# A change to a kernel

A Trainium2 kernel in raw Bass. Each change is traced through the code before it is run; then its result is given, and at the end why.

## The inputs

From the reference program:

~~~python
D_MODEL = 1024
BATCH = 1
SEQ = 256
DEPTH = 2
N_MEM = 256
DN_HEADS = 4
DN_DK = 128
DN_DV = 128
DN_CONV = 4
DN_CHUNK = 64
SWA_HEADS = 8
SWA_KV_HEADS = 2
SWA_DH = 64
WINDOW = 128
XA_HEADS = 4
XA_DH = 128
D_FF = 2816
N_BRANCH = 3
BRANCH_W = 512
DEEPNORM_ALPHA = (2 * DEPTH) ** 0.25
DEEPNORM_BETA = (8 * DEPTH) ** -0.25
LN_EPS = 1e-5
RMS_EPS = 1e-6
NEG_INF = -1e30
IN_SPLITS = (DN_HEADS * DN_DK, DN_HEADS * DN_DK, DN_HEADS * DN_DV, DN_HEADS, DN_HEADS,
             DN_HEADS * DN_DV, SWA_HEADS * SWA_DH, SWA_KV_HEADS * SWA_DH, SWA_KV_HEADS * SWA_DH,
             XA_HEADS * XA_DH, N_BRANCH * D_MODEL)
D_IN = sum(IN_SPLITS)
VALUE_SEGMENTS = (2, 8)
GROUP_WIDTH = D_MODEL // 4
N_GROUPS = 5
MIX_WIDTH = N_GROUPS * GROUP_WIDTH
POOL_WINDOWS = (2, 4, 8, 16)
POOL_CH = GROUP_WIDTH // len(POOL_WINDOWS)
CONV_WIDTH = 31
SHORT_CONV_WIDTH = 3
DIFF_HEADS = 4
DIFF_HEAD_DIM = GROUP_WIDTH // (2 * DIFF_HEADS)
MEM_HEADS = 4
Q_BLOCK = 128
PEER_HEADS = 8
def setup_inputs(seed=0):
    out = dict(first_inputs(seed))
    for name, value in second_inputs(seed + 1).items():
        if name != "x":
            out[name + "_2"] = value
    return out
def setup_inputs(seed=0):
    import zlib
    import numpy as np
    out = dict(_drawn_inputs(seed))
    spreads = {}
    factors = {'mem': 4.434,
     'mem_ln_g': 8.0,
     'mem_ln_b': 8.0,
     'dn_a_log': 2.8,
     'dn_norm_w': 8.0,
     'swa_sinks': 8.0,
     'w_mem_kv': 3.291,
     'conv_ln_g_2': 5.393,
     'conv_ln_b_2': 5.619,
     'diff_qk_norm_2': 5.92,
     'diff_subln_2': 6.026,
     'mem_norm_2': 4.252,
     'mem_qk_norm_2': 4.002,
     'group_norm_2': 2.775,
     'norm_ffn_2': 7.8}
    for name, (base, spread) in spreads.items():
        noise = np.random.default_rng([zlib.crc32(name.encode()), seed]).standard_normal(out[name].shape)
        drawn = base * np.exp(spread * noise) if base else spread * noise
        out[name] = __import__('jax').numpy.asarray(drawn.astype(out[name].dtype))
    for name, factor in factors.items():
        out[name] = (out[name] * factor).astype(out[name].dtype)
    return out
~~~

## The kernel

This version passes the check below. Parts that the changes do not touch are left out, as marked.

~~~python
import math
from contextlib import ExitStack
import numpy as np
import concourse.bass as bass
from concourse import mybir
F32 = mybir.dt.float32
U32 = mybir.dt.uint32
ALU = mybir.AluOpType
ACT = mybir.ActivationFunctionType
AX = mybir.AxisListType
P = 128
D = 1024
# ... lines 13 to 15 left out
DEPTH = 2
F = 2816
FC = F // P
# ... lines 19 to 26 left out
BLOCKS = 16
SLAB = BLOCKS * P
RING = 3
BANKS = 3
GU_SLABS = FC
DOWN_SLABS = KC * FC // BLOCKS
MEM_SLABS = 4
WIN_SLABS = 25
GATES_FROM = 13
STREAM_BANK = [w % BANKS for w in range(GATES_FROM)] + [w % 2 for w in range(GATES_FROM, WIN_SLABS)]
# ... lines 37 to 50 stand in the diff
W_SLABS = GU_SLABS + DOWN_SLABS
W_X, W_Y = (0, 1, 7), (6, 5, 2)
W_ACC = {1: 0, 2: 1, 6: 3, 3: 4, 5: 6, 7: 5, 4: 2}
# ... lines 54 to 72 left out
    def __init__(self, sem, per_layer, before=0):
        self.sem, self.per_layer, self.before = sem, per_layer, before
    def at(self, layer, n):
        return layer * self.per_layer + (self.before + n)
class Steps:
    def __init__(self, eng, sem):
        self.eng, self.sem, self.n = eng, sem, 0
# ... lines 80 to 87 left out
    def sig(name, per_layer, before=0):
        return Signal(sem(name), per_layer, before)
    def in_turn(name, *counts):
        one, at, all_ = sem(name), 0, sum(counts)
# ... lines 92 to 97 left out
def first_block(nc, stack, bank, x_tok, x_in, x_rows, stream, wba, params, mem_rows, mem_ln, ln_rows, consts):
    sem, sig, in_turn = signals_of(nc, stack)
    with ExitStack() as ctx:
        def sb(name, *shape):
            return ctx.enter_context(nc.sbuf_tensor(name, [P, *shape], F32))
        stat = bank[7]
        x = sb("x", KC, T)
        ring = sb("ring", RING, BLOCKS, P)
# ... lines 106 to 117 left out
        mem_n = sb("mem_n", KC, T)
# ... lines 119 to 134 left out
        kmem = sb("kmem", HEADS, T)
        vmem = sb("vmem", TT, HEADS * P)
# ... lines 137 to 185 left out
        slab_loaded = [sig(f"slab_loaded{k}", 16 * (SLABS // RING)) for k in range(RING)]
        slab_done = sig("slab_done", SLABS, RING)
# ... lines 188 to 191 left out
        t_ready = sig("t_ready", 2 * W_SLABS)
# ... lines 193 to 204 left out
        mem_evac = sig("mem_evac", 4)
# ... lines 206 to 246 left out
        def sync(sp, during_last):
            sp.sem_inc(slab_done.sem, RING)
            def fetch(n):
                sp.wait_ge(slab_done.sem, n + 1)
                sp.dma_start(ring[:, n % RING].rearrange("p b n -> p (b n)"),
                             stream[n]).then_inc(slab_loaded[n % RING].sem, 16)
            sp.dma_start(x[:, :, :], x_in).then_inc(x_loaded, 16)
            for n in range(RING):
                fetch(n)
            sp.dma_start(y, mem_rows).then_inc(mem_loaded, 16)
            sp.dma_start(memln[:, :], mem_ln).then_inc(mem_loaded, 16)
            sp.dma_start(cst[:, :], consts).then_inc(in_loaded, 16)
            sp.dma_start(prm_all[:, :, :], params).then_inc(in_loaded, 16)
            sp.dma_start(wba_all[:, :, :], wba).then_inc(in_loaded, 16)
# ... lines 261 to 270 stand in the diff
            def slab(l, s):
                pe.wait_ge(slab_loaded[s % RING].sem, slab_loaded[s % RING].at(l, 16 * (s // RING + 1)))
                return ring[:, s % RING]
            def two_tiles(out, w, rhs):
                for half in range(2):
                    for k in range(KC):
                        last = mm(out[:, half * T:half * T + T], w[:, half * KC + k, :], rhs[:, k, :],
                                  start=(k == 0), stop=(k == KC - 1))
                return last
            def x_waits(l, n, tt):
                pe.wait_ge(x_dve.sem, x_dve.at(l, 2 * n + tt + 1))
                pe.wait_ge(x_act.sem, x_act.at(l, 2 * n + tt + 1))
            def to_channels(l, n, tt, src):
                of_memory = l == 0 and n < 0
                b = LN_BANK
                pe.wait_ge(z_dve.sem, z_dve.at(l, 2 * n + tt + 1))
                if not of_memory:
                    pe.wait_ge(z_act.sem, z_act.at(l, 2 * n + tt + 1))
                for c in range(KC):
                    last = nc.tensor.transpose(bank[b + c // 4][:, (c % 4) * P:(c % 4) * P + P],
                                               src[:, tt, c * P:c * P + P], c_("ident"))
                last.then_inc(zT_done.sem, 1)
            def by_rows(l, n, lhs, chunks, at, ready):
                slabs = chunks // 2
# ... lines 295 to 301 left out
                for w in range(slabs - LAST):
                    slab(l, at + w)
# ... lines 304 to 309 left out
                tail = range(slabs - LAST, slabs)
                for w in tail:
                    slab(l, at + w)
# ... lines 313 to 326 left out
                if l < DEPTH - 1 or n < 2:
                    to_channels(l, n, 0, y)
                for w in tail[1:]:
                    for r in range(2):
                        last = part(w, r, 1, 1)
                    last.then_inc(slab_done.sem, 1)
# ... lines 333 to 338 stand in the diff
                    w, out = slab(l, at + j), bank[W_X[j % BANKS]]
                    free(j)
                    for at_k, lo in ((0, 0), (KC // 2, P)):
                        for k in range(KC // 2):
                            mm(out[:, lo:lo + P], w[:, at_k + k, :], x[:, at_k + k, 0:P], start=(k == 0), stop=(k == KC // 2 - 1))
                def both_tiles(j):
                    w, out_x, out_y = ring[:, (at + j) % RING], bank[W_X[j % BANKS]], bank[W_Y[j % BANKS]]
                    free(j)
                    pe.wait_ge(t_ready.sem, t_ready.at(l, f * W_SLABS + j + 1))
# ... lines 348 to 365 left out
                if not first:
                    x_waits(l, n, 0)
                first_tile(0)
                first_tile(1)
                if not first:
                    to_channels(l, n, 1, y)
                first_tile(2)
                if not first:
                    x_waits(l, n, 1)
                for j in range(GU_SLABS):
# ... lines 376 to 378 left out
                    if first and j == GU_SLABS // 2:
                        pe.wait_ge(in_loaded, IN_ALL)
                        to_channels(0, -1, 0, y)
                    if first and j == GU_SLABS // 2 + 1:
                        x_waits(0, -1, 0)
                        to_channels(0, -1, 1, y)
                if first:
                    x_waits(0, -1, 1)
                def product(w, i):
                    pair = ring[:, (at + GU_SLABS + w) % RING].rearrange("p b n -> p (b n)")
# ... lines 389 to 395 left out
                    elif i == 4:
                        lhs, rhs = hi[:, P:T], weight_sum(GU_SLABS + w, 4)
                    else:
                        q = {5: 1, 6: 2, 7: 3}[i]
                        lhs, rhs = hidden_sums(w, q)[:, w % 2, :], weight_sum(GU_SLABS + w, q)
                    return mm(bank[W_ACC[i]][:, :], lhs, rhs, start=(w == 0), stop=(w == DOWN_SLABS - 1))
                def down_ready(w):
                    slab(l, at + GU_SLABS + w)
                    pe.wait_ge(hs_ready.sem, hs_ready.at(l, 6 * f + w // 2 + 1))
                    pe.wait_ge(t_ready.sem, t_ready.at(l, f * W_SLABS + GU_SLABS + w + 1))
                pe.wait_ge(gu_summed.sem, gu_summed.at(l, f * FC + GU_SLABS - 1))
                for w in range(DOWN_SLABS - LAST):
# ... lines 408 to 413 left out
                    if w == 0:
                        pe.wait_ge(gu_summed.sem, gu_summed.at(l, f * FC + GU_SLABS))
                    product(w, 1)
                    product(w, 5).then_inc(slab_done.sem, 1)
                tail = range(DOWN_SLABS - LAST, DOWN_SLABS)
# ... lines 419 to 439 left out
                to_channels(l, 2 * f, 0, y)
            def ffn(l, f, at):
                for j in range(GU_SLABS):
                    w = slab(l, at + j)
                    out = bank[j % BANKS]
                    if j > 0:
                        pe.wait_ge(hid_ready.sem, hid_ready.at(l, f * FC + j - BANKS + 1))
                        two_tiles(out, w, x).then_inc(slab_done.sem, 1)
                    else:
                        n = 2 * f - 1
                        for tt in range(TT):
                            if tt == 1:
                                to_channels(l, n, 1, y)
                            x_waits(l, n, tt)
                            for half in range(2):
                                for k in range(KC):
                                    last = mm(out[:, half * T + tt * P:half * T + tt * P + P], w[:, half * KC + k, :],
                                              x[:, k, tt * P:tt * P + P], start=(k == 0), stop=(k == KC - 1))
                        last.then_inc(slab_done.sem, 1)
                    during_last(pe, j)
# ... lines 460 to 481 stand in the diff
                x_waits(l, 0, 1)
                pe.wait_ge(in_loaded, IN_ALL)
                wba_sb = wba_all[:, l].rearrange("p (k n) -> p k n", k=KC)
# ... lines 485 to 489 left out
                def project(w):
                    weights = slab(l, WIN_AT + w)
                    out = bank[STREAM_BANK[w]]
                    if w < BANKS:
                        pe.wait_ge(mem_evac.sem, mem_evac.at(l, 4))
                    else:
                        pe.wait_ge(stream_free[STREAM_BANK[w]].sem, stream_free[STREAM_BANK[w]].at(l, STREAM_USE[w]))
                    if w != 12:
                        two_tiles(out, weights, x).then_inc(slab_done.sem, 1)
# ... lines 499 to 554 left out
                def gate_half(i):
                    w = GATES_FROM + i // 2
                    out = bank[STREAM_BANK[w]][:, i % 2 * T:i % 2 * T + T]
                    if i % 2 == 0:
                        slab(l, WIN_AT + w)
# ... lines 560 to 586 left out
                def xa_scores_of(h):
# ... lines 588 to 591 left out
                    for qt in range(TT):
                        last = mm(bank[ATT[h % 2]][:, qt * T:qt * T + T], xaq[:, h, qt * P:qt * P + P],
                                  kmem[:, h, :], start=True, stop=True)
                    last.then_inc(xa_scores.sem, 1)
                def xa_transposes(h):
# ... lines 597 to 600 left out
                    for b in range(4):
                        qt, mt = b // 2, b % 2
                        last = nc.tensor.transpose(bank[ATT[h % 2]][:, b * P:b * P + P],
                                                   prob[:, (2 * h + qt) * T + mt * P:(2 * h + qt) * T + mt * P + P],
# ... lines 605 to 615 left out
                def sw_scores_of(h):
                    i, kv = h % 4, h // 4
# ... lines 618 to 635 left out
                def sw_output(pair):
                    pe.wait_ge(sw_tc.sem, sw_tc.at(l, 6))
                    for i in (2 * pair, 2 * pair + 1):
                        out = bank[ATT[pair]]
                        for qt in range(TT):
                            at = (i % 2) * T + qt * P
                            terms = [(kv, kt, 3 * (i + 4 * kv) + (0 if qt == 0 else 1 + kt))
                                     for kv in range(2) for kt in range(qt + 1)]
                            for n, (kv, kt, b) in enumerate(terms):
                                last = mm(out[:, at:at + P], vz[:, kt, kv, :], probT[:, b, :],
# ... lines 646 to 760 left out
                for r in range(3 * KC):
                    if r % 4 == 0:
                        w4 = slab(l, BR_AT + r // 4)
# ... lines 764 to 769 left out
                    if r % 4 == 3:
                        last.then_inc(slab_done.sem, 1)
                def merged_ready(k):
# ... lines 773 to 781 stand in the diff
                step.did(fn(eps[:, 2:3], eps[:, 0:1], ACT.Sqrt))
                step.join()
            def root(l, n, tt):
# ... lines 785 to 791 left out
            def by_channel(l, n, tt, dst, gain, shift):
                act.wait_ge(zT_done.sem, zT_done.at(l, 2 * n + tt + 1))
                for c in range(KC // 2, KC):
                    last = fn(dst[:, c, tt * P:tt * P + P], bank[LN_BANK + 1][:, (c % 4) * P:(c % 4) * P + P], ACT.Identity,
                              bias=shift[:, c:c + 1], scale=gain[:, c:c + 1])
                last.then_inc(x_act.sem, 1)
            def norm_params(l, n):
                act.wait_ge(in_loaded, IN_ALL)
                return (prm_all[:, l, LN_G + n * KC:LN_G + n * KC + KC], prm_all[:, l, LN_B + n * KC:LN_B + n * KC + KC])
            def rows_of_gain(l, n):
                act.dma_start(gb, ln_rows[3 * l + n]).then_inc(gb_loaded.sem, 16)
            def ffn_by_seven(l, f, at):
                for j in range(GU_SLABS):
                    act.wait_ge(slab_done.sem, slab_done.at(l, at + j + 1))
                    fn(outputs_of(j)[:, 7, :], bank[W_X[j % BANKS]][:, 0:P], ACT.Copy).then_inc(p1_copied.sem, 1)
                    act.wait_ge(gu_summed.sem, gu_summed.at(l, f * FC + j + 1))
                    fn(silu_sb[:, j % BANKS, :].rearrange("p (a t) -> p a t", a=TT), outputs_of(j)[:, 0:4:2, :],
                       ACT.Silu).then_inc(silu_ready.sem, 1)
                    if l == 0 and f == 0 and j == MEM_STATS_AT:
                        for tt in range(TT):
                            root(0, -1, tt)
                    if l == 0 and f == 0 and 0 <= j - GU_SLABS // 2 < TT:
                        act.wait_ge(mem_loaded, 32)
                        by_channel(0, -1, j - GU_SLABS // 2, mem_n, memln[:, 0:KC], memln[:, KC:2 * KC])
                    if j == GB_AT:
                        act.wait_ge(x_tok_ready.sem, x_tok_ready.at(l, 4 * f))
                        rows_of_gain(l, 2 * f)
                act.wait_ge(acc_done.sem, acc_done.at(l, ACC_AT[2 * f] + 1))
                fn(p1_sum, bank[W_ACC[1]][:, :], ACT.Copy).then_inc(p1_copied.sem, 1)
                root_table()
            def ffn(l, f, at):
                for j in range(GU_SLABS):
                    act.wait_ge(slab_done.sem, slab_done.at(l, at + j + 1))
                    fn(silu_sb[:, j % BANKS, :], bank[j % BANKS][:, 0:T], ACT.Silu).then_inc(silu_ready.sem, 1)
                    during_last(act, j)
                    if j == GB_AT:
# ... lines 828 to 849 stand in the diff
                fn(tiny[:, 0, :].rearrange("p (t n) -> p t n", t=TT), ba[:, :, 0:HEADS],
                   ACT.Sigmoid).then_inc(beta_ready.sem, 1)
                step.did(fn(tiny[:, 2, :], tiny[:, 1, :], ACT.Abs))
# ... lines 853 to 865 left out
                for w in range(6):
# ... lines 867 to 869 left out
                    evac_done(fn(pad[:, w % 3, :, CONV_TAPS - 1:], src[:, :].rearrange("p (a t) -> p a t", a=2),
                                 ACT.Copy), w)
# ... lines 872 to 897 left out
                for dst, at in ((xaq, 8), (swq, 10)):
                    for w in (at, at + 1):
                        evac_done(fn(dst[:, 2 * (w - at):2 * (w - at) + 2, :].rearrange("p h t -> p (h t)"),
                                     projected(w)[:, :], ACT.Copy), w)
                src = projected(12)
                for kv in range(2):
                    rows = slice(kv * SW_DH, (kv + 1) * SW_DH)
                    step.did(fn(kz[rows, kv, :], src[rows, 0:T], ACT.Copy))
                for kv in range(2):
                    cols = slice(kv * SW_DH, (kv + 1) * SW_DH)
                    last = fn(vz[:, :, kv, cols],
                              src[:, T:2 * T].rearrange("p (t c) -> p t c", t=TT)[:, :, cols], ACT.Copy)
                    if kv == 0:
                        step.did(last)
                evac_done(last, 12)
                def gate_raw(w):
                    r = 2 * (w - GATES_FROM)
                    evac_done(fn(gates[:, r:r + 2, :].rearrange("p r t -> p (r t)"), projected(w)[:, :], ACT.Copy), w)
                def copy_left(lev):
                    for tt in range(TT):
                        act.wait_ge(lq_done.sem, lq_done.at(l, 2 * lev + tt + 1))
                        fn(Q[:, tt].rearrange("p h c -> p (h c)"), bank[3 + tt][:, :],
                           ACT.Copy).then_inc(lq_copied.sem, 1)
# ... lines 921 to 927 left out
                def xa_copy(h):
                    act.wait_ge(xa_t.sem, xa_t.at(l, h + 1))
                    fn(probT[:, 4 * h:4 * h + 4, :].rearrange("p b q -> p (b q)"), bank[ATT[h % 2]][:, :],
                       ACT.Copy).then_inc(xa_tc.sem, 1)
                def xa_branch(pair):
                    act.wait_ge(xa_o.sem, xa_o.at(l, pair + 1))
                    fn(o_xa[:, 2 * pair:2 * pair + 2, :].rearrange("p h t -> p (h t)"), bank[ATT[pair]][:, :],
                       ACT.Copy).then_inc(xa_br.sem, 1)
                def copy_o(tt):
                    act.wait_ge(o_done.sem, o_done.at(l, tt + 1))
                    fn(o_dn[:, :, tt * P:tt * P + P], bank[5][:, :].rearrange("p (h c) -> p h c", h=HEADS),
                       ACT.Copy).then_inc(o_copied.sem, 1)
                def sw_copy(grp):
                    act.wait_ge(sw_t.sem, sw_t.at(l, grp + 1))
                    fn(probT[:, 4 * grp:4 * grp + 4, :].rearrange("p b q -> p (b q)"), bank[ATT[grp % 2]][:, :],
                       ACT.Copy).then_inc(sw_tc.sem, 1)
                def sw_branch(pair):
                    act.wait_ge(sw_o.sem, sw_o.at(l, pair + 1))
                    fn(o_sw[:, 2 * pair:2 * pair + 2, :].rearrange("p h t -> p (h t)"), bank[ATT[pair]][:, :],
                       ACT.Copy).then_inc(sw_br.sem, 1)
# ... lines 948 to 973 left out
                for tt in range(TT):
                    act.wait_ge(uw_done.sem, uw_done.at(l, tt + 1))
                    fn(u_sb[:, tt].rearrange("p h c -> p (h c)"), bank[3 + tt][:, :],
                       ACT.Copy).then_inc(u_copied.sem, 1)
# ... lines 978 to 1017 left out
                gate_sigmoid(6)
                gate_raw(24)
                gate_sigmoid(7)
# ... lines 1021 to 1034 stand in the diff
            def half_sums(tt, half):
                part = slice(half * HALF, half * HALF + HALF)
                step.join()
# ... lines 1038 to 1068 left out
            def by_channel(l, n, tt, dst, gain, shift):
                dve.wait_ge(zT_done.sem, zT_done.at(l, 2 * n + tt + 1))
                for c in range(KC // 2):
                    last = v.tensor_scalar(dst[:, c, tt * P:tt * P + P], bank[LN_BANK][:, c * P:c * P + P], gain[:, c:c + 1],
                                           shift[:, c:c + 1], ALU.mult, ALU.add)
                last.then_inc(x_dve.sem, 1)
            def weight_sums(l, f, at, i):
                slab = at + i
                loaded = slab_loaded[slab % RING]
                dve.wait_ge(loaded.sem, loaded.at(l, 16 * (slab // RING + 1)))
                if i >= 3:
                    dve.wait_ge(slab_done.sem, slab_done.at(l, slab - 2))
                w = ring[:, slab % RING].rearrange("p b n -> p (b n)")
                b11, b_1, b_2, b22 = (w[:, n * HALF:n * HALF + HALF] for n in range(4))
                b12, b21 = (b_2, b_1) if i < GU_SLABS else (b_1, b_2)
                t1, t2, t3, t4 = (weight_sum(i, q) for q in range(1, 5))
                step.did(v.tensor_tensor(t1, b12, b11, ALU.subtract))
                step.did(v.tensor_tensor(t3, b22, b12, ALU.subtract))
                dve.wait_ge(step.sem, step.n - 1)
                step.did(v.tensor_tensor(t2, b22, t1, ALU.subtract))
                step.join()
                v.tensor_tensor(t4, b21, t2, ALU.subtract).then_inc(t_ready.sem, 1)
# ... lines 1091 to 1119 left out
            def ffn_by_seven(l, f, at):
                if l == 0 and f == 0:
                    weight_sums(l, f, at, 0)
                x_sums(l, f)
                weight_sums(l, f, at, 1)
                for j in range(GU_SLABS):
                    r, out_x, out_y = outputs_of(j), bank[W_X[j % BANKS]], bank[W_Y[j % BANKS]]
# ... lines 1127 to 1137 left out
                    weight_sums(l, f, at, j + 2)
# ... lines 1139 to 1141 left out
                    if j % 4 == 3 or j == GU_SLABS - 1:
# ... lines 1143 to 1145 left out
                for i in range(GU_SLABS + 2, W_SLABS):
                    weight_sums(l, f, at, i)
            def norm_by_seven(l, n, end, before_last=None):
# ... lines 1149 to 1153 left out
                def part(of, tt, half):
                    return of[:, tt, half * HALF:half * HALF + HALF]
# ... lines 1156 to 1184 left out
                by_channel(l, n, 0, x, gain, shift)
# ... lines 1186 to 1192 left out
                by_channel(l, n, 1, x, gain, shift)
            def norm(l, n, end, before_last=None):
                dve.wait_ge(in_loaded, IN_ALL)
                gain = prm_all[:, l, LN_G + n * KC:LN_G + n * KC + KC]
                shift = prm_all[:, l, LN_B + n * KC:LN_B + n * KC + KC]
                residual(l, n, 0, 0, end)
                residual(l, n, 0, 1, end)
                scale_tile(l, n, 0)
                if l == DEPTH - 1 and n == 2:
                    last_rows(0)
                residual(l, n, 1, 0, end)
                if l < DEPTH - 1 or n < 2:
                    by_channel(l, n, 0, x, gain, shift)
                residual(l, n, 1, 1, end)
                scale_tile(l, n, 1)
                if before_last is not None:
                    before_last()
                if l < DEPTH - 1 or n < 2:
                    by_channel(l, n, 1, x, gain, shift)
                else:
                    last_rows(1)
# ... lines 1214 to 1220 left out
            def ffn(l, f, at):
                for j in range(GU_SLABS):
                    dve.wait_ge(silu_ready.sem, silu_ready.at(l, f * FC + j + 1))
                    v.scalar_tensor_tensor(hidden[:, j, :], silu_sb[:, j % BANKS, :], 0.5, bank[j % BANKS][:, T:2 * T], ALU.mult,
                                           ALU.mult).then_inc(hid_ready.sem, 1)
                    during_last(dve, j)
            def memory_norm(j):
# ... lines 1228 to 1236 left out
                if 0 <= j - GU_SLABS // 2 < TT:
                    by_channel(0, -1, j - GU_SLABS // 2, mem_n, memln[:, 0:KC], memln[:, KC:2 * KC])
# ... lines 1239 to 1242 left out
            step.did(v.memset(eps[:, 0:1], LN_EPS))
            step.did(v.memset(eps[:, 1:2], RMS_EPS))
            step.join()
# ... lines 1246 to 1253 stand in the diff
                                prm[:, DT_BIAS:DT_BIAS + HEADS].unsqueeze(1).broadcast_to([P, TT, HEADS]),
                                ALU.add).then_inc(a_shifted.sem, 1)
                dve.wait_ge(a_exp.sem, a_exp.at(l, 1))
# ... lines 1257 to 1376 left out
                def level_step(lev):
# ... lines 1378 to 1380 left out
                    for tt in range(TT):
# ... lines 1382 to 1384 left out
                        for m, b in ((X, dx), (Y, dy)):
                            if m is X and lev == len(LEVELS) - 1:
                                continue
                            flat = m[:, tt].rearrange("p h c -> p (h c)")
                            last = v.tensor_tensor(flat, flat, bank[b][:, :], ALU.subtract)
# ... lines 1390 to 1488 left out
                for r in range(3 * KC):
# ... lines 1490 to 1495 left out
                    if n > 0:
# ... lines 1497 to 1499 left out
                            step.did(last)
                            step.join()
                        else:
# ... lines 1503 to 1514 stand in the diff
            for l in range(DEPTH):
                for n in range(3):
                    pool.wait_ge(gb_loaded.sem, gb_loaded.at(l, 16 * (n + 1)))
# ... lines 1518 to 1547 left out
OUT2_SLABS = OUT2_BLOCKS // BLOCKS
# ... lines 1549 to 1593 left out
def second_block(nc, stack, bank, x_tok, stream, params, mem_rows, consts, keys, ffn_rows, peer_uv, out, rows_by_dve, rows_by_pool,
                 first_ident):
    sem, sig, in_turn = signals_of(nc, stack, "b_")
    with ExitStack() as ctx:
        def sb(name, *shape, dt=F32):
            return ctx.enter_context(nc.sbuf_tensor(name, [P, *shape], dt))
# ... lines 1600 to 1626 left out
        ring = sb("ring2", RING2, BLOCKS, P)
# ... lines 1628 to 1680 left out
        slab_done = sig("slab_done", SLABS2, RING2)
# ... lines 1682 to 1738 left out
        def fetch(sp, n):
            sp.wait_ge(slab_done.sem, n + 1)
            sp.dma_start(ring[:, n % RING2].rearrange("p b n -> p (b n)"),
                         stream[n // SLABS2 * (SLABS2 + 1) + n % SLABS2]).then_inc(slab_loaded[n % RING2], 16)
        def early_loads(sp, i):
            if i == 0:
                sp.sem_inc(slab_done.sem, RING2)
                sp.dma_start(tok, mem_rows).then_inc(mem_loaded, 16)
            elif i == 1:
                sp.dma_start(prm[:, :], params[0]).then_inc(prm_loaded.sem, 16)
            elif i == 2:
                sp.dma_start(cst[:, :], consts).then_inc(in_loaded, 16)
            else:
                fetch(sp, i - 3)
        def sync(sp):
            for n in range(RING2, DEPTH * SLABS2):
                if n % SLABS2 == S_DQ:
                    sp.wait_ge(u_used.sem, u_used.at(n // SLABS2 - 1, GATHERS - 2))
                fetch(sp, n)
                if n % SLABS2 == S_OUT:
                    l = n // SLABS2
                    sp.wait_ge(slab_done.sem, slab_done.at(l, S_DV + 1))
                    sp.dma_start(wq0.rearrange("p b n -> p (b n)"),
                                 stream[l * (SLABS2 + 1) + QUERY0_SLAB]).then_inc(wq0_loaded, 16)
            for tt in range(TT):
                for half in range(2):
                    sp.wait_ge(x_done.sem, x_done.at(DEPTH - 1, 2 * tt + half + 1))
                    part = slice(half * HALF, half * HALF + HALF)
                    sp.dma_start(out[tt, :, part], x_tok[:, tt, part]).then_inc(stored, 16)
            sp.wait_ge(stored, 16 * 2 * TT)
# ... lines 1769 to 1779 left out
        def tensor(pe):
            mm = nc.tensor.matmul
            tr = nc.tensor.transpose
            def slab(l, s):
                n = l * SLABS2 + s
                pe.wait_ge(slab_loaded[n % RING2], 16 * (n // RING2 + 1))
                return ring[:, n % RING2]
            def to_channels(l, n, tt):
                b = t_banks(l, n, tt)
                if n == 0:
                    pe.wait_ge(xz_dve.sem, xz_dve.at(l, tt + 1))
                    pe.wait_ge(xz_act.sem, xz_act.at(l, tt + 1))
                else:
                    pe.wait_ge(tok_ready.sem, tok_ready.at(l, tt + 1))
                for c in range(KC):
                    last = tr(bank[b[c // 4]][:, (c % 4) * P:(c % 4) * P + P], tok[:, tt, c * P:c * P + P], c_("ident"))
                last.then_inc(t_done.sem, 1)
# ... lines 1797 to 1799 left out
            def two_tiles(out_, w, rhs):
                for half in range(2):
                    for k in range(KC):
                        last = mm(out_[:, half * T:half * T + T], w[:, half * KC + k, :], rhs[:, k, :],
                                  start=(k == 0), stop=(k == KC - 1))
                return last
# ... lines 1806 to 1817 left out
            for l in range(DEPTH):
                def project(u):
# ... lines 1820 to 1825 left out
                    two_tiles(bank[u % MIX_BANKS], slab(l, u), src).then_inc(slab_done.sem, 1)
# ... lines 1827 to 2111 left out
        def scalar(act, step):
# ... lines 2113 to 2127 left out
            def over_root(l, tt):
                act.wait_ge(r_ready.sem, r_ready.at(l, tt + 1))
                fn(tok[:, tt, HALF:D], x_tok[:, tt, HALF:D], ACT.Copy, scale=ss[:, tt, 2:3]).then_inc(xz_act.sem, 1)
            def by_channel(l, n, tt):
                act.wait_ge(t_done.sem, t_done.at(l, 2 * n + tt + 1))
                b = t_banks(l, n, tt)[1]
                if n == 0:
                    for c in range(4, KC):
                        last = fn(xn[:, c, tt * P:tt * P + P], bank[b][:, (c - 4) * P:(c - 4) * P + P], ACT.Copy,
                                  scale=prm[:, M_NORM + c:M_NORM + c + 1])
                else:
                    last = fn(xn[:, 4:8, tt * P:tt * P + P], bank[b][:, :].rearrange("p (c t) -> p c t", c=4), ACT.Copy)
                last.then_inc(xn_act.sem, 1)
            for l in range(DEPTH):
# ... lines 2142 to 2207 left out
                for h in range(DF_HEADS):
                    act.wait_ge(dt_done.sem, dt_done.at(l, h + 1))
                    fn(dT[:, 4 * h:4 * h + 4, :].rearrange("p b q -> p (b q)"), bank[3 + h][:, :],
                       ACT.Copy).then_inc(dt_copied.sem, 1)
# ... lines 2212 to 2225 left out
                fn(cat[:, 4:6, :].rearrange("p c t -> p (c t)"), bank[2][:, :], ACT.Copy).then_inc(do_copied.sem, 1)
# ... lines 2227 to 2234 left out
                for h in range(MA_HEADS):
                    act.wait_ge(mt_done.sem, mt_done.at(l, h + 1))
                    fn(mT[:, 4 * h:4 * h + 4, :].rearrange("p b q -> p (b q)"), bank[3 + h][:, :],
                       ACT.Copy).then_inc(mt_copied.sem, 1)
# ... lines 2239 to 2264 left out
                def query(h):
                    act.wait_ge(slab_done.sem, slab_done.at(l, S_WQ + h + 1))
                    fn(qall[:, h].rearrange("p j t -> p (j t)"), bank[h % BANKS][:, :], ACT.Copy).then_inc(wq_copied.sem, 1)
# ... lines 2268 to 2327 left out
        def vector(dve, step):
# ... lines 2329 to 2338 left out
            def by_channel(l, n, tt):
                dve.wait_ge(t_done.sem, t_done.at(l, 2 * n + tt + 1))
                b = t_banks(l, n, tt)[0]
                if n == 0:
                    for c in range(4):
                        last = v.tensor_scalar(xn[:, c, tt * P:tt * P + P], bank[b][:, c * P:c * P + P],
                                               prm[:, M_NORM + c:M_NORM + c + 1], None, ALU.mult)
                else:
                    last = v.tensor_copy(xn[:, 0:4, tt * P:tt * P + P], bank[b][:, :].rearrange("p (c t) -> p c t", c=4))
                last.then_inc(xn_dve.sem, 1)
# ... lines 2349 to 2353 left out
            for l in range(DEPTH):
# ... lines 2355 to 2596 left out
                by_channel(l, 1, 1)
# ... lines 2598 to 2613 left out
                if l < DEPTH - 1:
                    dve.wait_ge(prm_loaded.sem, prm_loaded.at(l + 1, 16))
                    by_channel(l + 1, 0, 0)
# ... lines 2617 to 2656 left out
def tiles_of(w):
    k, n = w.shape
    return w.reshape(k // P, P, n // P, P).transpose(2, 1, 0, 3)
def rows_of(w):
    k, n = w.shape
    return w.reshape(k // (2 * P), 2, P, n).transpose(0, 2, 1, 3).reshape(k // (2 * P), P, BLOCKS, P)
def by_partition(v):
    return np.asarray(v).reshape(-1, P).T
# ... lines 2665 to 2683 stand in the diff
        order += [3336 + n * D + j * P + np.arange(P) for j in range(KC) for n in range(3)]
        put(l, WIN_AT, tiles_of(w[:, np.concatenate(order)]))
# ... lines 2686 to 2692 stand in the diff
    for l in range(DEPTH):
        conv = np.asarray(a["dn_conv_w"][l]).reshape(CONV_TAPS, 3, HEADS, P)[:, [1, 0, 2]]
        cols = [by_partition(a["ln_g"][l]), by_partition(a["ln_b"][l]),
                conv.transpose(3, 1, 2, 0).reshape(P, 3 * HEADS * CONV_TAPS), by_partition(a["dn_norm_w"][l])]
        cols += [np.broadcast_to(np.asarray(a[n][l]), (P, len(a[n][l]))) for n in ("dn_a_log", "dn_dt_bias", "swa_sinks")]
        out.append(np.concatenate(cols, axis=1))
    return np.stack(out, axis=1)
def shape_constants():
# ... lines 2701 to 2710 left out
    return np.concatenate([np.asarray(m[n], np.float32) for n in CONSTS] + [(s < CHUNK).astype(np.float32),
                                                                          (s >= CHUNK).astype(np.float32)], axis=1)
def first_arrays(a):
    ba = np.asarray(a["w_in"])[:, :, 1536:1544].reshape(DEPTH, KC, P, 8).transpose(2, 0, 1, 3).reshape(P, DEPTH, 64)
    chan = lambda m: np.ascontiguousarray(np.asarray(m)[0].reshape(T, KC, P).transpose(2, 1, 0))
    by_token = lambda m: np.ascontiguousarray(np.asarray(m)[0].reshape(TT, P, D).transpose(1, 0, 2))
    ln = np.stack([np.asarray(a["ln_g"]), np.asarray(a["ln_b"])], axis=2).reshape(3 * DEPTH, 1, 2, D)
# ... lines 2718 to 2724 left out
def slab_stream_2(a):
    slabs = np.empty((DEPTH, SLABS2 + 1, P, BLOCKS, P), np.float32)
    def two_tiles(w):
        return tiles_of(w).transpose(1, 0, 2, 3).reshape(P, BLOCKS, P)
    def by_chunk(w):
        return w.reshape(KC, P, GROUP).transpose(1, 0, 2).reshape(P, BLOCKS, P)
    for l in range(DEPTH):
        w = np.asarray(a["w_in_2"][l])
        kv = np.asarray(a["w_mem_kv_2"][l])
        at = {S_POOL: 0, S_CONV: 256, S_GATE: 512, S_DQ: 768, S_DK: 1024, S_H: 1536, S_BG: 1792, S_CG: 2048, S_UM: 2304}
        for s, c in at.items():
            slabs[l, s] = two_tiles(w[:, c:c + GROUP])
        slabs[l, S_DV] = by_chunk(w[:, 1280:1536])
        slabs[l, S_MEMK] = two_tiles(kv[:, 0:GROUP])
        slabs[l, S_MEMV] = by_chunk(kv[:, GROUP:])
        slabs[l, S_OUT:S_OUT + OUT2_SLABS] = rows_of(np.asarray(a["w_out_2"][l]))[list(OUT_ORDER)]
        wq = tiles_of(np.asarray(a["peer_wq_2"][l])).transpose(1, 0, 2, 3).reshape(P, PEER_HEADS, BLOCKS, P)
        slabs[l, QUERY0_SLAB] = wq[:, 0]
        slabs[l, S_WQ + 1:SLABS2] = wq.transpose(1, 0, 2, 3)[1:]
    return slabs.reshape(DEPTH * (SLABS2 + 1), P, SLAB)
def layer_params_2(a):
    out = np.zeros((DEPTH, P, M_COLS), np.float32)
    for l in range(DEPTH):
        o = out[l]
        for at, name in ((M_NORM, "norm_mix_2"), (M_MEM, "mem_norm_2"), (M_PSCALE, "pool_scale_2"),
                         (M_CG, "conv_ln_g_2"), (M_CB, "conv_ln_b_2"), (M_GROUP, "group_norm_2")):
            cols = by_partition(a[name][l])
            o[:, at:at + cols.shape[1]] = cols
        for at, name, taps in ((M_DW, "conv_dw_2", TAPS), (M_SW, "sconv_w_2", S_TAPS)):
            o[:, at:at + GT * taps] = np.asarray(a[name][l]).reshape(taps, GT, P).transpose(2, 1, 0).reshape(P, GT * taps)
        for at, g in ((M_DQ, a["diff_qk_norm_2"][l][0]), (M_DK, a["diff_qk_norm_2"][l][1]), (M_SUB, a["diff_subln_2"][l]),
                      (M_MQ, a["mem_qk_norm_2"][l][0]), (M_MK, a["mem_qk_norm_2"][l][1])):
            g = np.asarray(g)
# ... lines 2758 to 2760 left out
        o[:, M_LP:M_LP + 4 * DF_DH] = np.asarray(a["diff_lambda_2"][l]).reshape(1, -1)
        for w in range(4):
            i, half = w // 2, 64 * (w % 2)
            at = M_POOLW + i * P + half
            o[half:half + 64, at:at + 64] = np.asarray(a["pool_w_2"][l][w])
        o[:, M_PW:M_PW + GT * GT * P] = tiles_of(np.asarray(a["conv_pw_2"][l])).transpose(1, 0, 2, 3).reshape(P, -1)
    return out
def shape_constants_2():
    s, c = np.arange(P)[:, None], np.arange(P)[None, :]
    cols = [s == c, np.full((P, P), 1 / GROUP), (s // 32 == c // 32) / 32, (s // 64 == c // 64) / 64]
    q, k = np.arange(T).reshape(TT, P).T[:, None, :, None], np.arange(T)[None, None, None, :]
    slopes = 2.0 ** (-8.0 * np.arange(1, DF_HEADS + 1) / DF_HEADS)
    cols.append((-slopes[None, :, None, None] * np.abs(q - k)).reshape(P, -1))
# ... lines 2774 to 2778 left out
    return np.concatenate([np.asarray(m, np.float32) for m in cols], axis=1)
def second_arrays(a):
    return {
        "stream_2": slab_stream_2(a), "params_2": layer_params_2(a),
        "mem_rows_2": np.asarray(a["mem_2"])[0].reshape(TT, P, D).transpose(1, 0, 2),
        "keys_2": np.asarray(a["peer_subkeys_2"]).transpose(0, 4, 1, 2, 3).reshape(DEPTH, P, 2 * PEER_HEADS * KEYS),
        "ffn_rows_2": np.broadcast_to(np.asarray(a["norm_ffn_2"])[:, None, :], (DEPTH, P, D)),
        "consts_2": shape_constants_2(),
        "table_uv": np.concatenate([np.asarray(a["peer_u_2"]), np.asarray(a["peer_v_2"])], axis=2).reshape(DEPTH * EXPERTS, 2 * D),
    }
def build_program(nc, ap):
    with ExitStack() as ctx:
        bank = [ctx.enter_context(nc.psum_tensor(f"bank{i}", [P, 512], F32)) for i in range(8)]
# ... lines 2792 to 2801 left out
        def _(sp):
            f_sync(sp, early_loads)
            s_sync(sp)
# ... lines 2805 to 2834 left out
~~~

## The check

Each version is built for the chip and then run in the instruction-level simulator with its race detector on. The run must end, and the outputs must be finite and agree with the reference within bounds. A version can fail by a data race, a semaphore race, a deadlock, NaN or inf, wrong values, a read of memory that it has not written, or a refusal by the build. The simulator fills memory that was never written with NaN and refuses most reads of bytes that still belong to an earlier tile.

## Change 1, to the kernel above

~~~diff
--- before.py
+++ after.py
@@ -37,14 +37,17 @@
 STREAM_USE = [STREAM_BANK[:w].count(STREAM_BANK[w]) for w in range(WIN_SLABS)]
 BR_SLABS = 6
 OUT_SLABS = 4
-FFN1_AT = 0
-MEM_AT = FFN1_AT + GU_SLABS + DOWN_SLABS
+FFN1_AT = (0, 2)
+MEM_AT = GU_SLABS + DOWN_SLABS
 WIN_AT = MEM_AT + MEM_SLABS
 BR_AT = WIN_AT + WIN_SLABS
 OUT_AT = BR_AT + BR_SLABS
-FFN2_AT = OUT_AT + OUT_SLABS
+FFN2_AT = (OUT_AT + OUT_SLABS + 1, OUT_AT + OUT_SLABS)
 MEM_STATS_AT, GB_AT = 4, 12
-SLABS = FFN2_AT + GU_SLABS + DOWN_SLABS
+SLABS = OUT_AT + OUT_SLABS + GU_SLABS + DOWN_SLABS
+K_AHEAD_AT = (OUT_AT + OUT_SLABS, SLABS + 1)
+K_AHEAD_BANK = 7
+V_BANKS = ((2, 0), (1, 0))
 assert SLABS % RING == 0
 LAST = 3
 HALF = 512
@@ -261,10 +264,10 @@
             sp.dma_start(x_tok[:, :, :], x_rows).then_inc(in_loaded, 16)
             for n in range(RING, DEPTH * SLABS):
                 fetch(n)
-                early = n - ((DEPTH - 1) * SLABS + FFN2_AT + 6)
+                early = n - ((DEPTH - 1) * SLABS + FFN2_AT[DEPTH - 1] + 6)
                 if 0 <= early < EARLY_LOADS:
                     if early == 0:
-                        sp.wait_ge(slab_done.sem, slab_done.at(DEPTH - 1, FFN2_AT))
+                        sp.wait_ge(slab_done.sem, slab_done.at(DEPTH - 1, FFN2_AT[DEPTH - 1]))
                     during_last(sp, early)
         def tensor(pe, during_last):
             mm = nc.tensor.matmul
@@ -333,6 +336,8 @@
             def ffn_by_seven(l, f, at):
                 n, first = 2 * f - 1, l == 0 and f == 0
                 def free(j):
+                    if j == W_X.index(K_AHEAD_BANK) and not first:
+                        pe.wait_ge(mem_evac.sem, mem_evac.at(1, 1 if l == 0 else 2))
                     if j >= BANKS:
                         pe.wait_ge(gu_summed.sem, gu_summed.at(l, f * FC + j - BANKS + 1))
                 def first_tile(j):
@@ -460,22 +465,28 @@
                 def ready(k):
                     pe.wait_ge(hid_ready.sem, hid_ready.at(l, f * FC + k + 1))
                 by_rows(l, 2 * f, hidden, FC, at + GU_SLABS, ready)
+            def next_keys(s):
+                two_tiles(bank[K_AHEAD_BANK], slab(0, K_AHEAD_AT[s]), mem_n).then_inc(slab_done.sem, 1)
             pe.wait_ge(x_loaded, 16)
             for l in range(DEPTH):
-                ffn_by_seven(l, 0, FFN1_AT)
+                ffn_by_seven(l, 0, FFN1_AT[l])
+                if l == 0:
+                    for s in range(2):
+                        w = slab(l, MEM_AT + s)
+                        two_tiles(bank[s], w, mem_n).then_inc(slab_done.sem, 1)
+                        if s == 0:
+                            x_waits(l, 0, 0)
+                            to_channels(l, 0, 1, y)
+                    pe.wait_ge(mem_evac.sem, mem_evac.at(l, 1))
                 for s in range(2):
-                    w = slab(l, MEM_AT + s)
-                    two_tiles(bank[s], w, mem_n).then_inc(slab_done.sem, 1)
-                    if s == 0:
+                    if l > 0 and s == 1:
                         x_waits(l, 0, 0)
                         to_channels(l, 0, 1, y)
-                pe.wait_ge(mem_evac.sem, mem_evac.at(l, 1))
-                for s in range(2):
                     w = slab(l, MEM_AT + 2 + s)
                     for kk in range(4):
                         k = 4 * s + kk
                         for mt in range(TT):
-                            last = mm(bank[2 if mt == 0 else 0][:, :], mem_n[:, k, mt * P:mt * P + P],
+                            last = mm(bank[V_BANKS[l][mt]][:, :], mem_n[:, k, mt * P:mt * P + P],
                                       w[:, 4 * kk:4 * kk + 4, :].rearrange("p b n -> p (b n)"),
                                       start=(k == 0), stop=(k == KC - 1))
                     last.then_inc(slab_done.sem, 1)
@@ -773,9 +784,11 @@
                     pe.wait_ge(mg_ready.sem, mg_ready.at(l, k + 1))
                 by_rows(l, 1, merged, KC, OUT_AT, merged_ready)
                 if seven_products(l, 1):
-                    ffn_by_seven(l, 1, FFN2_AT)
+                    next_keys(0)
+                    ffn_by_seven(l, 1, FFN2_AT[l])
+                    next_keys(1)
                 else:
-                    ffn(l, 1, FFN2_AT)
+                    ffn(l, 1, FFN2_AT[l])
         def scalar(act, step, during_last):
             fn = nc.scalar.activation
             def root_table():
@@ -828,22 +841,30 @@
                         act.wait_ge(x_tok_ready.sem, x_tok_ready.at(l, 4 * f))
                         rows_of_gain(l, 2 * f)
                 root_table()
+            def keys_of(s, b):
+                fn(kmem[:, 2 * s:2 * s + 2, :].rearrange("p h t -> p (h t)"), bank[b][:, :],
+                   ACT.Copy).then_inc(mem_evac.sem, 1)
+            def next_keys(s):
+                act.wait_ge(slab_done.sem, slab_done.at(0, K_AHEAD_AT[s] + 1))
+                keys_of(s, K_AHEAD_BANK)
             act.wait_ge(zeroed, 1)
             for l in range(DEPTH):
                 prm = prm_all[:, l]
-                ffn_by_seven(l, 0, FFN1_AT)
+                ffn_by_seven(l, 0, FFN1_AT[l])
                 scaled(l, 0, 0)
                 by_channel(l, 0, 0, x, *norm_params(l, 0))
                 scaled(l, 0, 1)
-                for s in range(2):
-                    act.wait_ge(slab_done.sem, slab_done.at(l, MEM_AT + s + 1))
-                    fn(kmem[:, 2 * s:2 * s + 2, :].rearrange("p h t -> p (h t)"), bank[s][:, :],
-                       ACT.Copy).then_inc(mem_evac.sem, 1)
-                    if s == 0:
-                        by_channel(l, 0, 1, x, *norm_params(l, 0))
+                if l == 0:
+                    for s in range(2):
+                        act.wait_ge(slab_done.sem, slab_done.at(l, MEM_AT + s + 1))
+                        keys_of(s, s)
+                        if s == 0:
+                            by_channel(l, 0, 1, x, *norm_params(l, 0))
+                else:
+                    by_channel(l, 0, 1, x, *norm_params(l, 0))
                 act.wait_ge(slab_done.sem, slab_done.at(l, MEM_AT + 4))
                 for mt in range(TT):
-                    fn(vmem[:, mt, :], bank[2 if mt == 0 else 0][:, :], ACT.Copy).then_inc(mem_evac.sem, 1)
+                    fn(vmem[:, mt, :], bank[V_BANKS[l][mt]][:, :], ACT.Copy).then_inc(mem_evac.sem, 1)
                 act.wait_ge(ba_done.sem, ba_done.at(l, 1))
                 ba = stat[:, 0:4 * HEADS].rearrange("p (t n) -> p t n", t=TT)
                 act.wait_ge(a_shifted.sem, a_shifted.at(l, 1))
@@ -1021,14 +1042,18 @@
                 root_table()
                 for tt in range(TT):
                     scaled(l, 1, tt)
+                    if l < DEPTH - 1 and tt == 1:
+                        next_keys(0)
                     by_channel(l, 1, tt, x, *norm_params(l, 1))
                 if seven_products(l, 1):
-                    ffn_by_seven(l, 1, FFN2_AT)
+                    ffn_by_seven(l, 1, FFN2_AT[l])
                 else:
-                    ffn(l, 1, FFN2_AT)
+                    ffn(l, 1, FFN2_AT[l])
                 for tt in range(TT):
                     scaled(l, 2, tt)
                     if l < DEPTH - 1:
+                        if tt == 1:
+                            next_keys(1)
                         by_channel(l, 2, tt, x, *norm_params(l, 2))
         def vector(dve, step, during_last):
             v = nc.vector
@@ -1246,8 +1271,8 @@
             dve.sem_inc(zeroed, 1)
             for l in range(DEPTH):
                 prm = prm_all[:, l]
-                ffn_by_seven(l, 0, FFN1_AT)
-                norm_by_seven(l, 0, MEM_AT)
+                ffn_by_seven(l, 0, FFN1_AT[l])
+                norm_by_seven(l, 0, FFN1_AT[l] + W_SLABS)
                 dve.wait_ge(ba_done.sem, ba_done.at(l, 1))
                 ba = stat[:, 0:4 * HEADS].rearrange("p (t n) -> p t n", t=TT)
                 v.tensor_tensor(tiny[:, 1, :].rearrange("p (t n) -> p t n", t=TT), ba[:, :, HEADS:2 * HEADS],
@@ -1503,12 +1528,12 @@
                             last.then_inc(mg_ready.sem, 1)
                             dve.wait_ge(mg_ready.sem, mg_ready.at(l, j + 1))
                 if seven_products(l, 1):
-                    norm(l, 1, FFN2_AT, lambda: weight_sums(l, 1, FFN2_AT, 0))
-                    ffn_by_seven(l, 1, FFN2_AT)
-                    norm_by_seven(l, 2, SLABS, lambda: weight_sums(l + 1, 0, FFN1_AT, 0))
+                    norm(l, 1, OUT_AT + OUT_SLABS, lambda: weight_sums(l, 1, FFN2_AT[l], 0))
+                    ffn_by_seven(l, 1, FFN2_AT[l])
+                    norm_by_seven(l, 2, FFN2_AT[l] + W_SLABS, lambda: weight_sums(l + 1, 0, FFN1_AT[l + 1], 0))
                 else:
-                    norm(l, 1, FFN2_AT)
-                    ffn(l, 1, FFN2_AT)
+                    norm(l, 1, OUT_AT + OUT_SLABS)
+                    ffn(l, 1, FFN2_AT[l])
                     norm(l, 2, SLABS)
         def gpsimd(pool, step):
             g = nc.gpsimd
@@ -2665,19 +2690,25 @@
 def sw_order(offset=0):
     return np.concatenate([offset + h * SW_DH + np.arange(SW_DH) for i in range(4) for h in (i, i + 4)])
 def slab_stream(a):
-    slabs = np.empty((DEPTH, SLABS, P, BLOCKS, P), np.float32)
+    slabs = np.empty((DEPTH * SLABS, P, BLOCKS, P), np.float32)
     def put(l, at, tiles):
         flat = np.ascontiguousarray(tiles.transpose(1, 0, 2, 3)).reshape(P, -1, BLOCKS, P)
-        slabs[l, at:at + flat.shape[1]] = flat.transpose(1, 0, 2, 3)
+        put_slabs(l, at, flat.transpose(1, 0, 2, 3))
+    def put_slabs(l, at, of):
+        slabs[l * SLABS + at:l * SLABS + at + len(of)] = of
     for l in range(DEPTH):
-        for at, name in ((FFN1_AT, "ffn1"), (FFN2_AT, "ffn2")):
+        for at, name in ((FFN1_AT[l], "ffn1"), (FFN2_AT[l], "ffn2")):
             gu = tiles_of(np.asarray(a[name + "_w_gu"][l]))
             gu = gu.reshape(2, FC, P, KC, P).transpose(1, 0, 2, 3, 4).reshape(2 * FC, P, KC, P)
             put(l, at, gu)
-            slabs[l, at + GU_SLABS:at + GU_SLABS + DOWN_SLABS] = rows_of(np.asarray(a[name + "_w_down"][l]))
+            put_slabs(l, at + GU_SLABS, rows_of(np.asarray(a[name + "_w_down"][l])))
         kv = np.asarray(a["w_mem_kv"][l])
-        put(l, MEM_AT, tiles_of(kv[:, 0:512]))
-        slabs[l, MEM_AT + 2:MEM_AT + 4] = kv[:, 512:1024].reshape(2, 4, P, 4, P).transpose(0, 2, 1, 3, 4).reshape(2, P, BLOCKS, P)
+        if l == 0:
+            put(l, MEM_AT, tiles_of(kv[:, 0:512]))
+        else:
+            for s in range(2):
+                put(0, K_AHEAD_AT[s], tiles_of(kv[:, s * 2 * P:(s + 1) * 2 * P]))
+        put_slabs(l, MEM_AT + 2, kv[:, 512:1024].reshape(2, 4, P, 4, P).transpose(0, 2, 1, 3, 4).reshape(2, P, BLOCKS, P))
         w = np.asarray(a["w_in"][l])
         order = [np.arange(512, 1024), np.arange(0, 512), np.arange(1024, 1536), np.arange(1544, 2056),
                  np.arange(2824, 3336), sw_order(2056), np.arange(2568, 2824)]
@@ -2686,7 +2717,7 @@
         br = np.asarray(a["w_branch"][l])
         br = [tiles_of(m) for m in (br[0], br[1][sw_order()], br[2])]
         put(l, BR_AT, np.stack([br[r % 3][r // 3] for r in range(3 * KC)]))
-        slabs[l, OUT_AT:OUT_AT + OUT_SLABS] = rows_of(np.asarray(a["w_out"][l]))
+        put_slabs(l, OUT_AT, rows_of(np.asarray(a["w_out"][l])))
     return slabs.reshape(DEPTH * SLABS, P, SLAB)
 def layer_params(a):
     out = []
~~~

### Trace

1. The hunks, in order.
 - Constants: FFN1_AT and FFN2_AT become per-layer tuples; new K_AHEAD_AT, K_AHEAD_BANK = 7, V_BANKS; SLABS is rewritten.
 - sync: `early` indexes FFN2_AT[DEPTH - 1].
 - PE `free(j)`: a wait on mem_evac for the bank 7 trip.
 - PE `next_keys`, plus the memory section: layer 0 projects keys in banks 0 and 1 as before; layer 1 projects only values, into banks 1 and 0.
 - PE end of layer: next_keys(0) before and next_keys(1) after the second FFN of layer 0.
 - ACT: keys_of and next_keys (bank 7 to kmem), with the memory copies split by layer.
 - ACT norms 1 and 2: next_keys between scaled and by_channel for tt = 1.
 - DVE: new offsets and new `end` arguments.
 - Host stream: a flat slab array, with layer 1 keys put at layer 0 offsets.

2. Slab numbering. FC = 22, GU_SLABS = 22, DOWN_SLABS = 8·22/16 = 11, W_SLABS = 33. MEM_AT = 33, WIN_AT = 37, BR_AT = 62, OUT_AT = 68, the out slabs end at 72, and SLABS = 72 + 33 = 105, divisible by 3. Layer 0 runs FFN1 0–32, K 33–34, V 35–36, the mixer to 71, K ahead 72, and FFN2 73–105. Global 105 is layer 1's slab 0 and K_AHEAD_AT[1] = 106 is its slab 1. Layer 1 runs FFN1 2–34, V 35–36, and FFN2 72–104. Every number from 0 to 209 occurs once, in PE consumption order.

3. Do indices above SLABS break the signals? slab(0, 106) waits on slab_loaded[1].at(0, 16·36) = 576. Layer 1 slab 1 in the per-layer form is 560 + 16 = 576. slab_done.at(0, 107) = 110, and slab_done.at(1, 2) = 105 + 5 = 110. Ring slots agree because 105 % 3 = 0. The linear `at` closes this.

4. Host stream. `tiles_of(kv[:, s * 2 * P:(s + 1) * 2 * P])` is (2, P, 8, P). `put` makes it (P, 1, 16, P), then one slab of [P, 16, P], which two_tiles reads as half*KC + k. That is heads 2s and 2s+1, matching `kmem[:, 2 * s:2 * s + 2, :]`. The rows_of pieces have length 11 and 4, and V has length 2 at l·105 + 35. No row stays unfilled.

5. mem_evac counts, per_layer 4. Layer 0 gives 2 keys and 2 values, which is 4. next_keys(0) gives 5, next_keys(1) gives 6, and layer 1 values give 7 and 8. `project` in layer 1 waits at(1, 4) = 8. In `free`, W_X.index(7) = 2: l = 0, f = 1 waits at(1, 1) = 5; l = 1, f = 0 waits at(1, 2) = 6. Only ACT increments it, in order. The counts agree.

6. Bank 7 for next_keys(1). Is it free after the layer 0 second FFN? Its last gate-up trip is j = 20. Before the down products finish, PE passes `gu_summed.at(l, f * FC + GU_SLABS)`, after all 22 trips. W_ACC uses banks 0, 1, 3, 4, 6, 5, 2, never 7. Layer 1's first write of bank 7 is first_tile(2), which calls free(2) and waits for the copy. Closed by W_ACC and free.

7. Bank 7 for next_keys(0). It follows by_rows(l, 1), before any wait on tile 1. Could by_rows use bank 7? Its bank choice is in lines that are left out. Printed evidence: the plain ffn uses banks 0–2. LN_BANK and its neighbour must avoid every W_X and W_Y bank, because to_channels runs amid the first FFN's trips, so they are 3 and 4. Bank 7 is named `stat`. These fit rows outside bank 7 but do not prove it. Earlier mixer reads of stat feed merged, on which by_rows waits through mg_ready. A residual doubt stays with the unseen by_rows banks.

8. kmem overwritten early. Layer 0's xa_scores_of reads kmem on PE. ACT writes kmem only after slab_done of slab 72, carried by a later PE matmul. The Trainium skill (TensorE: Matmul & The Clock Gate) says MATMULs start and complete in program order, so the old reads are over. Layer 1's reads follow the wait for 8 in project. mem_n was already read in layer 1 by the old code, and this change adds no writer. Whether an FFN scratch view shares kmem bytes is in left-out lines; kmem is a separate `sb` allocation.

9. Layer 1 value banks. s = 0 now writes banks 1 and 0 straight after ffn_by_seven, before tile 1's to_channels. What still reads them? W_ACC puts product 1 in bank 0 and product 2 in bank 1. The printed sums (t1 = b12 − b11, t2 = b22 − t1, t3 = b22 − b12, t4 = b21 − t2, with product 4 using `hi[:, P:T]`) are Winograd's form. There product 2 enters only the first tile's first half, while product 1 enters all four blocks and is kept in p1_sum. `to_channels(l, 2 * f, 0, y)` at the end of ffn_by_seven waits for z_dve and z_act of tile 0, so those reads are over. The old code wrote the first keys to bank 0 at this same point. Product 4, needed by tile 1, sits in bank 2, which the new layer 1 values avoid. Projection into bank 2 comes after x_waits(l, 0, 1). Closed by that to_channels.

10. Accumulation over s = 0 and 1 in banks 1 and 0 is interrupted only by transposes into LN banks, so the PSUM first-matmul clearing, which the Trainium skill limits to one bank, does not disturb it. Each matmul fills a whole bank, so the two groups share none.

11. Deadlock at norm 1. PE: by_rows, including transposes of tile 0, then next_keys(0), needing slab 72, whose fetch needs slab 69 done, and no tile 1 signal. ACT: scaled tile 1, waits for 72, copies, then by_channel tile 1. PE's transposes of tile 1 come after z of tile 1, which scaled precedes. first_tile(2) needs slab 75, hence 72 done, which PE has issued. DVE weight_sums 0 needs slab 73, hence 70 done. No cycle.

12. Deadlock at norm 2. PE issues next_keys(1) after tile 0's transposes; slab 106 needs 103 done. DVE's weight_sums(1, 0, 2, 0) needs global 107 loaded, hence 104 done. Its i = 2 needs global 109, hence 106 done, which is next_keys(1). ACT copies before by_channel tile 1, and free(2) is then met. No cycle.

13. Ends on DVE. norm_by_seven(0, 0) keeps 33; for layer 1 it is 2 + 33 = 35. norm(l, 1) keeps 72. norm_by_seven(0, 2) is 73 + 33 = 106, past the last down slab 105. weight_sums' `slab - 2` rule still names slab − 3, since FFN slabs are consecutive. The early-load offset is unchanged at 72 + 6.

14. ACT layer 1 memory. by_channel tile 1 waits on zT_done from PE's to_channels in s = 1; x_waits(l, 0, 0) there is met by by_channel tile 0. Then slab_done.at(1, 37) covers both value slabs, and copies read V_BANKS[1] = (1, 0) as written.

15. Weighing. Every printed numbering, wait and bank hand-over closes. The riskiest new access is next_keys(0)'s write of bank 7 without a tile 1 wait; its reader is guarded by free's mem_evac wait, and only the hidden by_rows banks leave doubt. The early layer 1 write of bank 1 closes on to_channels tile 0. The forecast is a pass.

Verdict before the run: it passes the check (chance of passing: 85 in 100).

### Result

The version passed the check. It also gave the right result on a Trainium2 chip.

## Why change 1 passed

A near version failed with a data race:

~~~text
PsumBankConflict: PSUM bank conflict (core 0): PE WRITE(bank7) and the earlier Activation READ(bank7) both use PSUM bank 7, partitions 0-31, and nothing orders them: the earlier instruction is Activation instruction #266 and engine PE is only synchronized with Activation instructions through #265.
Prior Instruction I-9420 : ACT Activation wait:S[slab_done]>=110 out=[dt.float32@kmem_set+512:[[1024, 128], [1, 512]]] in=[dt.float32@bank7_set:[[512, 128], [1, 512]], 0, 1, 0] func=ActivationFunctionType.Copy  update:S[mem_evac]++1
[cut]
~~~

From that version to this one:

~~~diff
--- before.py
+++ after.py
@@ -48,4 +48,5 @@
 K_AHEAD_AT = (OUT_AT + OUT_SLABS, SLABS + 1)
 K_AHEAD_BANK = 7
+V_BANKS = ((2, 0), (1, 0))
 assert SLABS % RING == 0
 LAST = 3
@@ -337,5 +338,5 @@
                 def free(j):
                     if j == W_X.index(K_AHEAD_BANK) and not first:
-                        pe.wait_ge(mem_evac.sem, mem_evac.at(1, (f + 1) % 2 + 1) if l < f + 1 else 0)
+                        pe.wait_ge(mem_evac.sem, mem_evac.at(1, 1 if l == 0 else 2))
                     if j >= BANKS:
                         pe.wait_ge(gu_summed.sem, gu_summed.at(l, f * FC + j - BANKS + 1))
@@ -486,5 +487,5 @@
                         k = 4 * s + kk
                         for mt in range(TT):
-                            last = mm(bank[2 if mt == 0 else 0][:, :], mem_n[:, k, mt * P:mt * P + P],
+                            last = mm(bank[V_BANKS[l][mt]][:, :], mem_n[:, k, mt * P:mt * P + P],
                                       w[:, 4 * kk:4 * kk + 4, :].rearrange("p b n -> p (b n)"),
                                       start=(k == 0), stop=(k == KC - 1))
@@ -864,5 +865,5 @@
                 act.wait_ge(slab_done.sem, slab_done.at(l, MEM_AT + 4))
                 for mt in range(TT):
-                    fn(vmem[:, mt, :], bank[2 if mt == 0 else 0][:, :], ACT.Copy).then_inc(mem_evac.sem, 1)
+                    fn(vmem[:, mt, :], bank[V_BANKS[l][mt]][:, :], ACT.Copy).then_inc(mem_evac.sem, 1)
                 act.wait_ge(ba_done.sem, ba_done.at(l, 1))
                 ba = stat[:, 0:4 * HEADS].rearrange("p (t n) -> p t n", t=TT)
~~~

The easiest place to break is bank 7. `next_keys(1)` fills it after layer 0's last FFN, ACT empties it into kmem, and PE writes it again in layer 1's first FFN through `first_tile(2)`. Only this line in `free` orders that write after the copy: `pe.wait_ge(mem_evac.sem, mem_evac.at(1, 1 if l == 0 else 2))`. For l = 1 it waits for 4 + 2 = 6: four increments of layer 0, then the two copies made ahead.

The near version had `... if l < f + 1 else 0`. At l = 0, f = 1 it waited for 5, correctly. At l = 1, f = 0 the test 1 < 1 is false, so it waited for 0, which holds nothing. Its message names that pair's reader: an ACT Copy from bank7 with `wait:S[slab_done]>=110` into `kmem_set+512`. `slab_done.at(0, 107)` is 107 + 3 = 110, and offset 512 is `kmem[:, 2:4]`, so it is s = 1. The PE instruction is not named; likely it is the first matmul of `first_tile(2)`. The message states the rule: PE and ACT use of one PSUM bank in the same 32-partition quadrant must be ordered.

`V_BANKS[1] = (1, 0)` also differs. It keeps the early layer 1 values off bank 2, `W_ACC` of product 4. Not run in isolation.

The trace in hindsight. The forecast was right. Steps 5 and 6 decided it: 5 for l = 0, 6 for l = 1, and `first_tile(2)` as layer 1's first write of bank 7. Step 15 ranked next_keys(0) as riskiest, whereas the near version broke at the copy of next_keys(1).

Step 7 rested on the banks of by_rows, in left-out lines; step 8 on kmem having no second view; step 9 on the left-out residual lines for which tile uses product 2. The pass settles these three doubts for the simulator's check, and the chip run gave right values.

To carry over. When a PSUM bank is filled ahead across a layer boundary, evaluate the guard of its next writer for each (layer, FFN) pair and count the increments, since a conditional that yields 0 waits for nothing.
